# A change to a kernel

A Trainium2 kernel in raw Bass. Each change is traced through the code before it is run; then its result is given, and at the end why.

## The inputs

From the reference program:

~~~python
D_MODEL = 1024
BATCH = 1
SEQ = 1024
DEPTH = 1
N_MIXERS = 2
EPS = 1e-6
ATT_Q_HEADS = 16
ATT_KV_HEADS = 4
ATT_GROUP = ATT_Q_HEADS // ATT_KV_HEADS
ATT_HEAD_DIM = 64
WINDOW = 128
ATT_BLOCK = 128
REL_BUCKETS = 32
REL_MAX_DIST = 128
RET_HEADS = 4
RET_QK_DIM = D_MODEL // RET_HEADS
RET_V_DIM = 2 * RET_QK_DIM
RET_CHUNK = 128
ROPE_BASE = 10000.0
FFN_HIDDEN = -(-8 * D_MODEL // (3 * 256)) * 256
CHUNK = 64
N_MOD = 6
M_HEADS = 4
M_QK_DIM = 128
M_V_DIM = 256
M_QK_WIDTH = M_HEADS * M_QK_DIM
M_V_WIDTH = M_HEADS * M_V_DIM
CONV_WIDTH = 4
A_HEADS = 8
Q_LORA = 384
KV_LORA = 256
QK_NOPE = 128
QK_ROPE = 64
V_HEAD = 128
A_V_WIDTH = A_HEADS * V_HEAD
ROPE_THETA = 10000.0
Q_BLOCK = 128
N_BRANCHES = 2
IN_SIZES = (M_QK_WIDTH, M_QK_WIDTH, M_V_WIDTH, M_V_WIDTH, M_HEADS, M_HEADS,
            Q_LORA, KV_LORA, QK_ROPE, N_BRANCHES * D_MODEL)
D_IN = sum(IN_SIZES)
IN_SPLIT_POINTS = tuple(sum(IN_SIZES[:i + 1]) for i in range(len(IN_SIZES) - 1))
N_GROUPS = 4
def setup_inputs(seed=0):
    out = dict(first_inputs(seed))
    for name, value in second_inputs(seed + 1).items():
        if name != "x":
            out[name + "_2"] = value
    return out
def setup_inputs(seed=0):
    import zlib
    import numpy as np
    out = dict(_drawn_inputs(seed))
    spreads = {}
    factors = {'att_sink': 64.0,
     'mix_norm_pre': 3.931,
     'mix_norm_post': 2.864,
     'ffn_norm_pre': 2.675,
     'ffn_norm_post': 3.423,
     'mod_b_2': 3.458,
     'norm1_g_2': 8.0,
     'conv_b_2': 8.0,
     'igate_b_2': 64.0,
     'fgate_b_2': 7.545,
     'q_norm_g_2': 8.0,
     'kv_norm_g_2': 8.0,
     'w_uq_2': 3.751,
     'norm2_g_2': 5.39,
     'b_group_2': 7.762,
     'b_router_2': 8.0,
     'final_norm_g_2': 7.517}
    for name, (base, spread) in spreads.items():
        noise = np.random.default_rng([zlib.crc32(name.encode()), seed]).standard_normal(out[name].shape)
        drawn = base * np.exp(spread * noise) if base else spread * noise
        out[name] = __import__('jax').numpy.asarray(drawn.astype(out[name].dtype))
    for name, factor in factors.items():
        out[name] = (out[name] * factor).astype(out[name].dtype)
    return out
~~~

## The kernel

This version passes the check below. Parts that the changes do not touch are left out, as marked.

~~~python
from contextlib import ExitStack
import numpy as np
import concourse.bass as bass
from concourse import mybir
F32 = mybir.dt.float32
F32R = mybir.dt.float32r
I32 = mybir.dt.int32
U32 = mybir.dt.uint32
ACT = mybir.ActivationFunctionType
ALU = mybir.AluOpType
AX = mybir.AxisListType
P = 128
D = 1024
KD = D // P
S = 1024
NB = S // P
HALF = 512
EPS = 1e-6
FFN = 2816
KF = FFN // P
KIB = 1024
BASE = 16512
X_AT = BASE
A_AT = X_AT + 32 * KIB
B_AT = A_AT + 64 * KIB
W_AT = B_AT + 64 * KIB
C_AT = W_AT + 24 * KIB
FREE_AT = C_AT + 4 * KIB
# ... lines 29 to 33 left out
        self.psum = ctx.enter_context(nc.psum_tensor("psum", [P, 8, HALF], F32))
        at = C_AT
        self.ones = self.place("ones", [P, P], F32, at)
        self.ident = self.place("ident", [P, P], F32, at + 512)
        self.mod = self.place("mod", [P, 96], F32, at + 1024)
        self.gains = self.place("gains", [P, 8, KD], F32, at + 1408)
        self.act_c = self.place("act_c", [P, 2 * KD], F32, at + 1664)
        self.mod_bias = self.place("mod_bias", [P, 96], F32, at + 1792)
        self.eps = self.place("eps", [P, 1], F32, at + 2176)
        self.x = self.place("x_res", [P, KD, S], F32, X_AT)
    def place(self, name, shape, dt, at):
        return self.nc.alloc_sbuf_tensor_at(name, shape, dt, offset=at)
    def sem(self, name):
        s = self.nc.alloc_semaphore(name=name)
        self.sems.append(s)
        return s
# ... lines 50 to 53 left out
    def weights(self, name, kw, raw_at=None):
        at = W_AT if raw_at else W_AT + 8 * kw
        raw = self.place(name + "_w_raw", [P, 2, kw], F32, raw_at or W_AT)
# ... lines 57 to 61 left out
    def __init__(self, chip, name, w_dram, cond_at, mod_at, places, cols=384):
        self.chip, self.w_dram, self.cond_at, self.mod_at, self.COLS = chip, w_dram, cond_at, mod_at, cols
        self.w = (chip.place(name + "_w0", [P, self.SPLIT, self.COLS], F32, places[0]),
                  chip.place(name + "_w1", [P, KD - self.SPLIT, self.COLS], F32, places[1]))
        self.acc = chip.place(name + "_acc", [P, self.COLS], F32, FREE_AT)
        self.w_in, self.summed, self.turned = (chip.sem(f"{name}_{x}") for x in ("w_in", "summed", "turned"))
    def on_sp(self, sp, t):
        sp.wait_ge(self.summed, KD * t + KD)
        cut = self.SPLIT * self.COLS
        for w, part in zip(self.w, (slice(0, cut), slice(cut, KD * self.COLS))):
            sp.dma_start(w[:].rearrange("p k n -> p (k n)"),
                         self.w_dram[ds(t), :, part].rearrange("s p n -> p (s n)")).then_inc(self.w_in, 16)
# ... lines 74 to 98 left out
        at = self.mod_at
# ... lines 100 to 102 left out
    root, done = (chip.sem(f"{name}_{s}") for s in ("root", "done"))
    sums = chip.psum[:, bank:bank + n // HALF, :].rearrange("p h t -> p (h t)")
    def on_dve(dve):
        dve.wait_ge(root, 1)
        nc.vector.reciprocal(out[:], out[:]).then_inc(done, 1)
        dve.wait_ge(done, 1)
    def on_act(act):
        act.wait_ge(summed, 1)
        nc.scalar.activation(out[:], sums, ACT.Sqrt, scale=1.0 / width, bias=chip.eps[:, 0:1]).then_inc(root, 1)
    return on_dve, on_act
def norm_modulate(chip, name, xs, n_k, n, load_x=None, update=None, gain=None, scale_col=None, shift_col=None,
                  hi=None, lo=None, store_x=None, whole=None, beside=None):
# ... lines 115 to 123 left out
    x_in = [chip.sem(f"{name}_x_in{u}") for u in range(4)]
# ... lines 125 to 254 left out
def gemm(chip, name, w_dram, n_m, n_k, hi, lo, n, banks_read, on_act=None, on_dve=None, on_pool=None,
         on_sp=None, on_pe=None, start=None, end=None, chunks=1, raw_at=None, halves=None):
# ... lines 257 to 384 left out
def project(chip, name, w_dram, n_k, hi, lo, n, y, acc, post_gain, gate_col, chunks=1, raw_at=None, load_x=None, beside=None, halves=None):
    nc = chip.nc
    sq = [chip.place(f"{name}_sq{u}", [P, n], F32, FREE_AT + (5 + 4 * u) * KIB) for u in range(2)]
    coef = chip.place(name + "_coef", [P, KD], F32, FREE_AT + 13 * KIB + 256)
    squared, added, copied, coef_made = (chip.sem(f"{name}_{x}") for x in ("squared", "added", "copied", "coef_made"))
    x_in = chip.sem(name + "_x_in")
    def start_sp(sp):
        if load_x is not None:
            sp.dma_start(chip.x[:], load_x).then_inc(x_in, 16)
# ... lines 394 to 407 left out
    def on_act(act, j, u, sums, used, done):
        act.wait_ge(used, done)
        act.wait_ge(added, 2 * j + u + 1)
        nc.scalar.activation(sq[u][:], sums, ACT.Square).then_inc(squared, 1)
        if gate_col is None:
            nc.scalar.copy(tile_of(y, 2 * j + u), sums).then_inc(copied, 1)
        else:
            nc.scalar.activation(tile_of(y, 2 * j + u), sums, ACT.Identity, scale=coef[:, ds(2 * j + u)]).then_inc(copied, 1)
# ... lines 416 to 422 left out
    def on_dve(dve, j, u, sums, used, done):
        if beside:
            beside.on_dve(nc.vector, 2 * j + u)
        dve.wait_ge(squared, 2 * j + u + 3)
        dve.wait_ge(added, 2 * j + u + 2)
        nc.vector.tensor_tensor(acc[:], acc[:], sq[u][:], ALU.add).then_inc(added, 1)
# ... lines 429 to 446 left out
        silu_made, gated_made, hi_made, lo_made = (chip.sem(f"{nm}_{s}") for s in ("silu", "gated_", "g_hi_made", "g_lo_made"))
        def start_act(act):
            act.sem_inc(silu_made, 1)
        def on_act(act, j, u, sums, used, done):
            if u == 0:
                act.wait_ge(used, done)
                act.wait_ge(gated_made, j + 1)
                nc.scalar.activation(silu[:], sums, ACT.Silu).then_inc(silu_made, 1)
# ... lines 455 to 479 left out
def token_major(chip, pe, a_hi, a_lo, w_hi, w_lo, n_k, width, before, summed, bank=0):
# ... lines 481 to 489 left out
class BandWeights:
    KW = KD * P
    def __init__(self, chip, w_dram):
        self.nc, self.w_dram = chip.nc, w_dram
        self.raw = chip.place("ba_raw", [P, 2, self.KW], F32, B_AT + 24 * KIB)
        self.hi = chip.place("ba_w_hi", [P, 3, self.KW], F32R, W_AT)
        self.lo = chip.place("ba_w_lo", [P, 3, self.KW], F32R, W_AT + 12 * KIB)
        self.w_in = [chip.sem(f"ba_w_in{u}") for u in range(2)]
        self.hi_made, self.lo_made = chip.sem("ba_hi_made"), chip.sem("ba_lo_made")
# ... lines 499 to 509 left out
def opening(chip, A, h_hi, h_lo, v, bias, bias_table_dram, weights):
# ... lines 511 to 513 left out
    SH, SC = 0, KD
# ... lines 515 to 530 left out
    turned = chip.place("bias_turned", [P, AH, BAND], F32, B_AT + 32 * KIB)
# ... lines 532 to 535 left out
    x_in, sc_in, sh_in = ([chip.sem(f"op_{n}_in{u}") for u in range(4)] for n in ("x", "sc", "sh"))
# ... lines 537 to 707 left out
            v_.tensor_copy(bias[:], turned[:, :, ::-1]).then_inc(q["bias"], 1)
def band_attention(chip, weights, sink_dram, h_hi, h_lo, bias, v, y):
# ... lines 710 to 726 left out
    MX, NM, RS, RD = range(4)
# ... lines 728 to 737 left out
        def _(sp):
            sp.dma_start(sinks[:], sink_dram.broadcast_to([P, AH])).then_inc(sink_in, 16)
            with sp.Fori(1, AG) as g:
                for m in range(3):
                    weights.load(sp, g, m)
# ... lines 743 to 888 left out
    def __init__(self, chip, name, y, hi, lo, n_k, slot=0):
        self.nc, self.y, self.hi, self.lo, self.n_k, self.slot = chip.nc, y, hi, lo, n_k, slot
        self.hi_made, self.lo_made = chip.sem(name + "_hi_made"), chip.sem(name + "_lo_made")
    def on_act(self, act):
        for k in range(self.n_k):
            self.nc.scalar.copy(self.hi[:, k, :], self.y[:, k, :]).then_inc(self.hi_made, 1)
    def on_dve(self, dve):
        for k in range(self.n_k):
            dve.wait_ge(self.hi_made, k + 1)
            self.nc.vector.tensor_tensor(self.lo[:, k, :], self.y[:, k, :], self.hi[:, k, :].bitcast(F32),
                                         ALU.subtract).then_inc(self.lo_made, 1)
# ... lines 900 to 907 left out
    copied = chip.sem("lat_copied")
    def on_act(act, j, u, sums, used, done):
        act.wait_ge(used, done)
        nc.scalar.copy(tile_of(lat, 2 * j + u), sums).then_inc(copied, 1)
# ... lines 912 to 916 left out
    turned = chip.place("rk_turned", [P, S], F32, W_AT + 12 * KIB)
    loaded, made, folded = chip.sem("rk_loaded"), chip.sem("rk_made"), chip.sem("rk_folded")
    def on_sp(sp):
        sp.dma_start(table[:], rope_dram).then_inc(loaded, 16)
        sp.dma_start(fold[:], fold_dram).then_inc(loaded, 16)
    def on_dve(dve):
        dve.wait_ge(loaded, 32)
        nc.vector.tensor_tensor(turned[:], lat1, table[:], ALU.mult).then_inc(made, 1)
        dve.wait_ge(folded, 1)
        nc.vector.tensor_copy(key[:], chip.psum[:, 4:6, :].rearrange("p h t -> p (h t)"))
# ... lines 927 to 932 left out
def latent_attention(chip, w_dram, cq, ckv, table, key, y):
    nc = chip.nc
    WQ, WR, WK, WV, WN = 0, Q_K * P, 2 * Q_K * P, (2 * Q_K + KV_K) * P, (2 * Q_K + 2 * KV_K) * P
    raw = chip.place("la_raw", [P, WN], F32, W_AT)
# ... lines 937 to 950 left out
    MX, NM, RS, RD = range(4)
# ... lines 952 to 956 left out
    def two(b):
        return chip.psum[:, b:b + 2, :].rearrange("p h t -> p (h t)")
    with nc.Block() as block:
        @block.sync
        def _(sp):
            with sp.Fori(0, MH) as h:
                sp.wait_ge(lo_made, h + 1)
                sp.dma_start(raw[:], w_dram[ds(h), :, :].rearrange("h p n -> p (h n)")).then_inc(w_in, 16)
        @block.gpsimd
        def _(pool):
            pool.sem_inc(lo_made, 1)
            with pool.Fori(0, MH) as h:
                pool.wait_ge(hi_made, h + 1)
                nc.gpsimd.tensor_tensor(w_lo[:], raw[:], w_hi[:].bitcast(F32), ALU.subtract).then_inc(lo_made, 1)
# ... lines 971 to 1097 left out
XH, XV, TAPS = 4, 2, 4
def gate_rows(chip, gates, bias_dram, rows_dram, g_cols):
    nc = chip.nc
    r = chip.place("gr_rows", [XH, 7, S], F32, B_AT)
    bias = chip.place("gr_bias", [XH, 2], F32, FREE_AT)
    ONE, LI, F, T, B, G, M = range(7)
    g_blocks = chip.place("gr_blocks", [XH * NB, P], F32, FREE_AT + KIB)
    loaded, step, stored, g_in, g_turned = (chip.sem("gr_" + s) for s in ("loaded", "step", "stored", "g_in", "g_turned"))
    with nc.Block() as block:
        @block.sync
        def _(sp):
            sp.dma_start(bias[:], bias_dram).then_inc(loaded, 16)
            sp.wait_ge(step, 14)
            for i, row in enumerate((M, T, G)):
                sp.dma_start(rows_dram[i, :, :], r[:, row, :]).then_inc(stored, 16)
            sp.wait_ge(stored, 48)
            sp.dma_start(g_blocks[:], rows_dram[2, :, :].rearrange("h (n p) -> (h n) p", p=P)).then_inc(g_in, 16)
        @block.tensor
        def _(pe):
            pe.wait_ge(g_in, 16)
            nc.tensor.transpose(chip.psum[:, 0, 0:XH * NB], g_blocks[:], chip.ident[0:XH * NB, 0:XH * NB]).then_inc(g_turned, 1)
# ... lines 1119 to 1150 left out
def mlstm(chip, w_dram, wv_dram, conv_dram, rows_dram, g_cols, h_hi, h_lo, y):
    nc = chip.nc
    KW, VW, NT = KD * P, XV * P, 4
# ... lines 1154 to 1156 left out
    raw = chip.place("ml_raw", [P, 2, KW], F32, X_AT + 4 * KIB)
# ... lines 1158 to 1188 left out
    def two(b):
        return chip.psum[:, b:b + 2, :].rearrange("p h t -> p (h t)")
# ... lines 1191 to 1394 left out
def merge(chip, name, w_dram, h, branch, out, part_dram, last, halves):
    nc = chip.nc
    th = chip.place(name + "_th", [P, S], F32, FREE_AT)
    mix = chip.place(name + "_mix", [P, 2, S], F32, FREE_AT + 4 * KIB)
    part = chip.place(name + "_part", [P, S], F32, FREE_AT + 12 * KIB)
    th_made, mixed, part_in, stored, added = (chip.sem(f"{name}_{x}") for x in ("th_made", "mixed", "part_in", "stored", "added"))
# ... lines 1401 to 1412 left out
    def on_dve(dve, j, u, sums, used, done):
# ... lines 1414 to 1431 left out
    def start_sp(sp):
        if not last:
            sp.sem_inc(stored, 16)
# ... lines 1435 to 1440 left out
def gated_output(chip, w_dram, hi, lo, gate_col, load_x, halves):
# ... lines 1442 to 1444 left out
    sq = [chip.place(f"go_sq{u}", [P, S], F32, FREE_AT + (8 + 4 * u) * KIB) for u in range(2)]
    halved, added, squared, summed = (chip.sem("go_" + x) for x in ("halved", "added", "squared", "summed"))
    x_in = [chip.sem(f"go_x_in{u}") for u in range(2)]
    def start_sp(sp):
        for u in range(2):
            sp.sem_inc(x_in[u], 16)
    def on_sp(sp, j, u):
        m = 2 * j + u
        sp.wait_ge(halves.lo_made, m + 1)
        sp.wait_ge(x_in[u], 16 * j + 16)
        sp.dma_start(tile_of(chip.x, m), load_x[:, ds(m), :].rearrange("p m t -> p (m t)")).then_inc(x_in[u], 16)
    def start_act(act):
        act.sem_inc(summed, 1)
    def on_act(act, j, u, sums, used, done):
        act.wait_ge(added, 2 * j + u + 3)
        act.wait_ge(summed, 2 * j + u + 1)
        nc.scalar.activation(sq[u][:], tile_of(chip.x, 2 * j + u), ACT.Square).then_inc(squared, 1)
# ... lines 1462 to 1467 left out
    def on_dve(dve, j, u, sums, used, done):
# ... lines 1469 to 1473 left out
        dve.wait_ge(summed, 2 * j + u + 1)
        nc.vector.tensor_tensor(acc[:], acc[:], sq[1 - u][:], ALU.add).then_inc(summed, 1)
    gemm(chip, "go", w_dram, KD, KD, hi, lo, S, lambda pe, j, u: pe.wait_ge(added, 2 * j + u + 1),
         on_act=on_act, on_dve=on_dve, on_sp=on_sp, start={"act": start_act, "dve": start_dve, "sp": start_sp}, halves=halves)
    return acc, sq[1]
G, EPG, TOPK, DE = 4, 8, 2, 256
NE = G * EPG
N_MORE = (TOPK * S - NE) // P
# ... lines 1482 to 1489 stand in the diff
    rstd = chip.place("n3_rstd", [P, S], F32, W_AT + 12 * KIB)
    wr = chip.place("ro_wr", [P, KD, N_OUT], F32, W_AT)
    br = chip.place("ro_br", [N_OUT, 1], F32, W_AT + 2 * KIB)
    coef = chip.place("n3_coef", [P, KD], F32, W_AT + 2 * KIB + 64)
    at = W_AT + 3 * KIB
    s8 = chip.place("ro_s8", [P, 16, NB], F32, at)
    g4 = chip.place("ro_g4", [P, 3, NB, G], F32, at + KIB)
    e8 = chip.place("ro_e8", [P, 5, NB, EPG], F32, at + 2 * KIB)
# ... lines 1498 to 1504 stand in the diff
    both = chip.place("ro_both", [P, TOPK, NB, NE], F32, FREE_AT + 9 * KIB)
    blk = chip.place("ro_blk", [P, N_MORE, NE], F32, FREE_AT + 11 * KIB)
# ... lines 1507 to 1510 left out
    at = FREE_AT + 16 * KIB
    iota = chip.place("ro_iota", [P, P], F32, at)
    upper = chip.place("ro_upper", [P, P], F32, at + 512)
    tok = chip.place("ro_tok", [P, TOPK, NB], F32, at + KIB)
    row = chip.place("ro_row", [P, 1], F32, at + KIB + 64)
# ... lines 1516 to 1526 stand in the diff
    def two(b):
        return chip.psum[:, b:b + 2, :].rearrange("p h t -> p (h t)")
# ... lines 1529 to 1532 left out
    with nc.Block() as block:
        @block.sync
        def _(sp):
            sp.dma_start(wr[:].rearrange("p k n -> p (k n)"), wr_dram).then_inc(q["small_in"], 16)
            sp.dma_start(br[:], br_dram).then_inc(q["small_in"], 16)
# ... lines 1538 to 1552 stand in the diff
                nc.gpsimd.iota(tok[:, c, :], pattern=[[TOPK * P, NB]], base=c - TOPK * S, channel_multiplier=TOPK,
# ... lines 1554 to 1561 left out
            pool.wait_ge(q["bits"], 7)
# ... lines 1563 to 1569 stand in the diff
                if t >= 2:
                    pe.wait_ge(q["copied"], t - 1)
# ... lines 1572 to 1575 left out
                mm.then_inc(q["turned"], 1)
            for n in range(2):
# ... lines 1578 to 1586 stand in the diff
                    mm = nc.tensor.matmul(chip.psum[0:N_OUT, 2 + n, :], wr[:, k, :], half(h[:, k, :], n),
# ... lines 1588 to 1593 left out
            mm.then_inc(q["logits"], 1)
# ... lines 1595 to 1614 left out
        def _(act):
            def copy(t):
                act.wait_ge(q["turned"], t + 1)
                i = t - NB
                if i >= 2:
                    act.wait_ge(t_stored[i % 2], 16 * (i // 2))
                nc.scalar.copy(x_tm[:, t, :] if t < NB else tm[:, i % 2, :], two(4 + 2 * (t % 2))).then_inc(q["copied"], 1)
            def whole(n):
                for k in range(KD):
                    act.wait_ge(q["t"], KD * n + k + 1)
                    nc.scalar.activation(half(h[:, k, :], n), tt[k % 4][:], ACT.Identity, scale=coef[:, k:k + 1],
                                         bias=chip.mod[:, shift_col + k:shift_col + k + 1]).then_inc(q["whole"], 1)
            nc.scalar.activation(warm[:], chip.ones[:, 0:1], ACT.Sqrt)
            for n in range(2):
                act.wait_ge(q["summed"], n + 1)
                nc.scalar.activation(half(rstd, n), chip.psum[:, n, :], ACT.Sqrt, scale=1.0 / D, bias=chip.eps[:, 0:1])\
# ... lines 1631 to 1636 stand in the diff
                copy(t)
            whole(1)
            act.wait_ge(q["small_in"], 32)
            for n in range(2):
                act.wait_ge(q["product"], n + 1)
                nc.scalar.activation(half(lgt, n), chip.psum[0:N_OUT, 2 + n, :], ACT.Identity, bias=br[:, 0:1]).then_inc(q["lgt"], 1)
# ... lines 1643 to 1645 left out
            nc.scalar.activation(g4[:, 1, :, :], g4[:, 0, :, :], ACT.Exp).then_inc(q["exps"], 1)
            nc.scalar.activation(s8[:, 7, :], s8[:, 6, :], ACT.Exp).then_inc(q["exps"], 1)
        @block.vector
        def _(dve):
            n_links = [0]
            def link(instruction):
                n_links[0] += 1
                instruction.then_inc(q["link"], 1)
# ... lines 1654 to 1659 stand in the diff
                dve.wait_ge(q["rstd"], n + 1)
                for k in range(KD):
                    if KD * n + k >= 4:
                        dve.wait_ge(q["whole"], KD * n + k - 3)
# ... lines 1664 to 1690 left out
            v.tensor_tensor(m, o32[:, 0, :, :], o32[:, 1, :, :], ALU.add).then_inc(q["m_made"], 1)
# ... lines 1692 to 1697 left out
            v.tensor_tensor(o32[:, 3, :, :], csum[:].rearrange("p e t -> p t e"), m, ALU.subtract).then_inc(q["before"], 1)
# ... lines 1699 to 1701 left out
            dve.sem_inc(q["exps"], 1)
# ... lines 1703 to 1722 left out
            link(v.tensor_reduce(slot[:], both[:].rearrange("p c t e -> p (c t) e"), axis=AX.X, op=ALU.add))
            link(v.tensor_copy(slot_i[:, 0, :], slot[:]))
# ... lines 1725 to 1731 stand in the diff
                link(v.tensor_tensor(of_blk[:, js, :], iota[:, 0:N_BLK].rearrange("p (o n) -> p o n", o=1).broadcast_to(wide),
# ... lines 1733 to 1735 left out
                v.tensor_tensor(of_blk[:, js, :], of_blk[:, js, :], col(tok[:, c, :]).broadcast_to(wide),
                                ALU.mult).then_inc(q["hot"], 1)
# ... lines 1738 to 1741 left out
            v.tensor_copy(more_rows[:], blk_e[:, 1, :])
# ... lines 1743 to 1755 stand in the diff
        order.append(more)
        more += 1
        for _ in range(2):
# ... lines 1759 to 1762 left out
class ExpertWeights:
    CH, GC, DC = 1024, 4, 2
    def __init__(self, chip, gu_dram, d_dram):
# ... lines 1766 to 1768 left out
        self.d_raw = [chip.place(f"ex_d_raw{u}", [P, self.DC * self.CH], F32, at)
                      for u, at in enumerate((A_AT + 48 * KIB, B_AT + 48 * KIB, B_AT + 16 * KIB))]
# ... lines 1771 to 1777 stand in the diff
            engine.wait_ge(more, 16 * (e - NE + 1))
        else:
            engine.wait_ge(own[i % 3], 16 * sum(k % 3 == i % 3 and self.order[k] < NE for k in range(i + 1)))
# ... lines 1781 to 1784 left out
    def load_more_g(self, pool, i, rows):
        pool.indirect_dma_start(out=self.g_raw[i % 3][:], out_offset=None, in_=self.gu_dram[:, :],
                                in_offset=bass.IndirectOffsetOnAxis(ap=rows, axis=0),
                                bounds_check=NE * P - 1, oob_is_err=False).then_inc(self.more_g_in, 16)
    def load_more_d(self, pool, i, rows):
# ... lines 1790 to 1796 stand in the diff
    LAST = N_BLK - 1
# ... lines 1798 to 1804 left out
    sil = chip.place("ex_silu", [P, DE], F32, FREE_AT + 8 * KIB)
    a_tm = chip.place("ex_a", [P, DE], F32, FREE_AT + 9 * KIB)
# ... lines 1807 to 1815 stand in the diff
    def flat(t, i):
# ... lines 1817 to 1826 left out
            engine.wait_ge(q["d_lo_made"], DC * (i - 2))
# ... lines 1828 to 1833 stand in the diff
                    raw.load_g(sp, i, order[i])
# ... lines 1835 to 1856 stand in the diff
                if i + 3 <= LAST and order[i + 3] >= NE:
# ... lines 1858 to 1865 left out
                    store(i - 1)
# ... lines 1867 to 1872 stand in the diff
                pe.wait_ge(x_in[i % 3], 16 * (i // 3 + 1))
# ... lines 1874 to 1878 left out
                mm.then_inc(q["x_turned"], 1)
# ... lines 1880 to 1894 left out
            def down(i):
# ... lines 1896 to 1899 left out
                for n in range(DC):
# ... lines 1901 to 1905 left out
                    mm.then_inc(q["d_used"], 1)
            def turn_a(i):
                pe.wait_ge(q["a_made"], i + 1)
                for n in range(DC):
# ... lines 1910 to 1915 stand in the diff
                if i >= 1:
# ... lines 1917 to 1922 left out
        def _(act):
# ... lines 1924 to 1972 left out
                    copy_out(i - 1)
# ... lines 1974 to 1979 stand in the diff
                dve.wait_ge(q["g_hi_made"], GC * i + n + 1)
# ... lines 1981 to 1989 left out
            def split_a(i):
                dve.wait_ge(q["a_hi_made"], i + 1)
                nc.vector.tensor_tensor(a_lo[:, i % 2, :], psum_a(i), a_hi[:, i % 2, :].bitcast(F32),
                                        ALU.subtract).then_inc(q["a_lo_made"], 1)
            def gated(i):
# ... lines 1995 to 2004 stand in the diff
                    split_a(i - 1)
# ... lines 2006 to 2013 left out
                    split_g(i + 1, 3)
# ... lines 2015 to 2107 stand in the diff
        low = 32 * KIB
        bias_rows = nc.dram_tensor("bias_rows", [AH, HALF], F32).ap()
        x_mid = nc.dram_tensor("x_mid", [P, KD, S], F32).ap()
# ... lines 2111 to 2117 stand in the diff
        h = pair("h1", A_AT)
        bias = chip.place("bias", [P, AH, BAND], F32, X_AT)
# ... lines 2120 to 2161 left out
        squares = gated_output(chip, A["w_out"], merged_s[0], merged_s[1], 64, x_mid,
                     halves=Halves(chip, "me_s", merged, merged_s[0], merged_s[1], KD))
# ... lines 2164 to 2180 stand in the diff
        return w.reshape(chunks, n_k, P, n_m, P).transpose(3, 0, 2, 1, 4).reshape(n_m * chunks, P, n_k * P)
# ... lines 2182 to 2224 left out
    gains = [columns(I[k][0]) for k in ("mix_norm_pre", "mix_norm_post", "ffn_norm_pre", "ffn_norm_post",
# ... lines 2226 to 2246 left out
        "w_route": row_tiles(np.concatenate([I["w_group_2"][0], I["w_router_2"][0]], 1)),
# ... lines 2248 to 2265 left out
~~~

## The check

Each version is built for the chip and then run in the instruction-level simulator with its race detector on. The run must end, and the outputs must be finite and agree with the reference within bounds. A version can fail by a data race, a semaphore race, a deadlock, NaN or inf, wrong values, a read of memory that it has not written, or a refusal by the build. The simulator fills memory that was never written with NaN and refuses most reads of bytes that still belong to an earlier tile. The race detector takes semaphore waits and drains, with what follows from them, as order. Queue order serves between TensorE's matmuls and transposes, except in the row-tile case below; on another engine it does not order a compute instruction's write after an earlier compute instruction's read, whatever the distance. It also counts as data races, when nothing orders them, two engines on one PSUM bank and 32-partition quadrant, reads included; two matmuls from different row tiles of one tiling mode into one bank and quadrant; and two Pool instructions in which different Q7 cores both read or both write the same 16 partitions, the cores being counted from each operand's start partition. A wait on an engine's compute instruction covers its earlier compute instructions. Most reads of SBUF or PSUM bytes last written under another tensor's name are refused, padding included.

## Change 1, to the kernel above

~~~diff
--- before.py
+++ after.py
@@ -1482,8 +1482,8 @@
 N_BLK = NE + N_MORE
 N_OUT = G + NE
 FAR = 1000.0
-def norm_route(chip, gain, scale_col, shift_col, wr_dram, br_dram, h, h_tm_dram, x_tm, weights, more_rows, place_ids, token_ids,
-               xg, raw, squares):
+def norm_route(chip, gain, scale_col, shift_col, wr_dram, br_dram, h, h_tm_dram, x_tm, slot_w, more_rows, token_ids,
+               xg, raw, squares, sums_dram, gate_col, gate_r, weights, in_blk, of_blk):
     nc = chip.nc
     x = chip.x
     tt = [chip.place(f"n3_t{u}", [P, HALF], F32, B_AT + (56 + 2 * u) * KIB) for u in range(4)]
@@ -1498,7 +1498,7 @@
     prod = chip.place("ro_prod", [P, NB, G, EPG], F32, at + 4 * KIB)
     lgt = chip.place("ro_logits_t", [N_OUT, S], F32, W_AT + 8 * KIB)
     o32 = chip.place("ro_o32", [P, 6, NB, NE], F32, FREE_AT)
-    c32 = chip.place("ro_c32", [P, 5, NE], F32, FREE_AT + 6 * KIB)
+    c32 = chip.place("ro_c32", [P, 5, NE], F32, FREE_AT + 14 * KIB)
     n32 = chip.place("ro_n32", [P, 2, NE], I32, FREE_AT + 6 * KIB + 640)
     keep = chip.place("ro_keep", [P, NE, NB], F32, FREE_AT + 7 * KIB)
     csum = chip.place("ro_csum", [P, NE, NB], F32, FREE_AT + 8 * KIB)
@@ -1516,11 +1516,13 @@
     own = chip.place("ro_own", [P, NE], F32, at + KIB + 128)
     beyond = chip.place("ro_beyond", [P, NE], F32, at + KIB + 256)
     warm = chip.place("ro_warm", [P, 1], F32, at + KIB + 384)
-    in_blk = chip.place("ro_in_blk", [P, TOPK * NB, P], F32, X_AT)
-    of_blk = chip.place("ro_of_blk", [P, TOPK * NB, N_BLK], F32, X_AT + 8 * KIB)
+    place_ids = chip.place("ro_place", [P, N_BLK], I32, at + KIB + 480)
+    zero = chip.place("ro_zero", [P, D // 4], F32, at + 2 * KIB)
+    diag = xg[2][:].rearrange("p (k t) -> p k t", k=KD)
     tm = chip.place("ro_tm", [P, 2, D], F32, X_AT + 16 * KIB)
     names = ("small_in", "bits", "coef", "summed", "root", "rstd", "t", "whole", "product", "lgt",
-             "logits", "turned", "copied", "exps", "link", "m_made", "before", "ranked", "hot", "placed")
+             "logits", "turned", "copied", "exps", "link", "m_made", "before", "ranked", "hot", "placed",
+             "zero_made", "zeroed", "cleared", "ids", "diag_made", "spread", "gate_made")
     q = {n: chip.sem("ro_" + n) for n in names}
     t_stored = [chip.sem(f"ro_t_stored{u}") for u in range(2)]
     GL, EL = slice(0, G), slice(G, N_OUT)
@@ -1538,15 +1540,19 @@
             for i in range(2):
                 raw.load_g(sp, i, i)
                 raw.load_d(sp, i, i)
+            sp.wait_ge(q["zero_made"], 1)
+            for c in range(4):
+                sp.dma_start(sums_dram[:, c * (D // 4):(c + 1) * (D // 4)].rearrange("(i p) d -> p i d", p=P),
+                             zero[:].rearrange("p (o d) -> p o d", o=1).broadcast_to([P, NB, D // 4])).then_inc(q["zeroed"], 16)
             for i in range(NB):
                 sp.wait_ge(q["copied"], NB + i + 1)
                 sp.dma_start(h_tm_dram[i * P:(i + 1) * P, :], tm[:, i % 2, :]).then_inc(t_stored[i % 2], 16)
             raw.load_g(sp, 2, 2)
             raw.load_d(sp, 2, 2)
-            for u in range(2):
-                sp.wait_ge(t_stored[u], 16 * NB // 2)
+            sp.wait_ge(q["zeroed"], 64)
         @block.gpsimd
         def _(pool):
+            nc.gpsimd.memset(zero[:], 0.0).then_inc(q["zero_made"], 1)
             nc.gpsimd.iota(iota[:], pattern=[[1, P]], base=0, channel_multiplier=0,
                            allow_small_or_imprecise_dtypes=True).then_inc(q["bits"], 1)
             for c in range(TOPK):
@@ -1563,7 +1569,15 @@
             nc.gpsimd.affine_select(out=upper[:], in_=upper[:], compare_op=ALU.is_gt, fill=0.0, base=0,
                                     pattern=[[1, P]], channel_multiplier=-1).then_inc(q["bits"], 1)
             for u in range(3):
-                nc.gpsimd.memset(xg[u][:], 0.0)
+                if u == 2:
+                    pool.wait_ge(q["spread"], 1)
+                nc.gpsimd.memset(xg[u][:], 0.0).then_inc(q["cleared"], 1)
+            pool.wait_ge(q["cleared"], 3)
+            pool.wait_ge(q["ids"], 2)
+            for u in range(2):
+                pool.wait_ge(t_stored[u], 16 * NB // 2)
+            for i in range(3):
+                raw.gather(nc.gpsimd, i, xg, h_tm_dram, token_ids)
         @block.tensor
         def _(pe):
             def turn(t):
@@ -1578,9 +1592,15 @@
                 nc.tensor.matmul(chip.psum[:, n, :], chip.ones[:], half(squares[0], n), start=True, stop=False)
                 nc.tensor.matmul(chip.psum[:, n, :], chip.ones[:], half(squares[1], n), start=False, stop=True)\
                     .then_inc(q["summed"], 1)
+            pe.wait_ge(q["diag_made"], 1)
+            for n in range(2):
+                mm = nc.tensor.matmul(chip.psum[:, 2 + n, :], chip.ones[:], diag[:, 4 * n:4 * n + 4, :].rearrange("p k t -> p (k t)"),
+                                      start=True, stop=True)
+            mm.then_inc(q["spread"], 1)
             for t in range(4):
                 turn(t)
             pe.wait_ge(q["small_in"], 32)
+            pe.wait_ge(q["gate_made"], 1)
             for n in range(2):
                 for k in range(KD):
                     pe.wait_ge(q["whole"], KD * n + k + 1)
@@ -1631,6 +1651,8 @@
                     .then_inc(q["root"], 1)
             for t in range(2):
                 copy(t)
+            act.wait_ge(q["spread"], 1)
+            nc.scalar.copy(gate_r[:], two(2)).then_inc(q["gate_made"], 1)
             act.wait_ge(q["coef"], 1)
             whole(0)
             for t in range(2, 4):
@@ -1654,6 +1676,9 @@
                 dve.wait_ge(q["link"], n_links[0])
             v = nc.vector
             v.scalar_tensor_tensor(coef[:], chip.mod[:, scale_col:scale_col + KD], 1.0, gain, ALU.add, ALU.mult).then_inc(q["coef"], 1)
+            v.tensor_tensor(diag, chip.ident[:].rearrange("p (o t) -> p o t", o=1).broadcast_to([P, KD, P]),
+                            chip.mod[:, gate_col:gate_col + KD].rearrange("p (k o) -> p k o", o=1).broadcast_to([P, KD, P]),
+                            ALU.mult).then_inc(q["diag_made"], 1)
             for n in range(2):
                 dve.wait_ge(q["root"], n + 1)
                 v.reciprocal(half(rstd, n), half(rstd, n)).then_inc(q["rstd"], 1)
@@ -1725,7 +1750,6 @@
             link(v.tensor_scalar(slot_i[:, 1, :], slot_i[:, 0, :], 7, None, ALU.logical_shift_right))
             link(v.tensor_scalar(slot_i[:, 2, :], slot_i[:, 0, :], P - 1, None, ALU.bitwise_and))
             link(v.tensor_copy(slot_f[:], slot_i[:, 1:3, :]))
-            dve.wait_ge(q["turned"], NB)
             for c in range(TOPK):
                 js = slice(c * NB, (c + 1) * NB)
                 wide = [P, NB, N_BLK]
@@ -1743,13 +1767,13 @@
             dve.wait_ge(q["exps"], 3)
             link(v.tensor_reduce(s8[:, 3, :], g4[:, 1, :, :], axis=AX.X, op=ALU.add))
             link(v.scalar_tensor_tensor(s8[:, 4, :], s8[:, 7, :], 1.0, s8[:, 3, :], ALU.add, ALU.mult))
-            link(v.reciprocal(s8[:, 5, :], s8[:, 4, :]))
-            link(v.tensor_copy(weights[:, :, 0], s8[:, 5, :]))
-            v.tensor_tensor(weights[:, :, 1], s8[:, 5, :], s8[:, 7, :], ALU.mult)
+            link(v.reciprocal(weights[:, 0, :], s8[:, 4, :]))
+            link(v.tensor_tensor(weights[:, 1, :], weights[:, 0, :], s8[:, 7, :], ALU.mult))
             dve.wait_ge(q["placed"], 1)
-            link(v.tensor_scalar(of_blk[:, 0, :], chip.psum[:, 3, 0:N_BLK], float(TOPK * S), None, ALU.add))
-            link(v.tensor_copy(place_ids[:], of_blk[:, 0, :]))
-            v.tensor_scalar(token_ids[:], place_ids[:], 1, None, ALU.logical_shift_right)
+            link(v.tensor_scalar(blk[:, 0:2, :].rearrange("p b e -> p (b e)")[:, 0:N_BLK], chip.psum[:, 3, 0:N_BLK], float(TOPK * S), None, ALU.add))
+            v.tensor_copy(place_ids[:], blk[:, 0:2, :].rearrange("p b e -> p (b e)")[:, 0:N_BLK]).then_inc(q["ids"], 1)
+            dve.wait_ge(q["ids"], 1)
+            v.tensor_scalar(token_ids[:], place_ids[:], 1, None, ALU.logical_shift_right).then_inc(q["ids"], 1)
 def expert_order():
     order, own, more = [0, 1, 2], 3, NE
     while len(order) < N_BLK:
@@ -1771,7 +1795,12 @@
         self.g_in = [chip.sem(f"ex_g_in{u}") for u in range(3)]
         self.d_in = [chip.sem(f"ex_d_in{u}") for u in range(3)]
         self.more_g_in, self.more_d_in = chip.sem("ex_more_g_in"), chip.sem("ex_more_d_in")
+        self.x_in = [chip.sem(f"ex_x_in{u}") for u in range(3)]
         self.order = expert_order()
+    def gather(self, pool, i, xg, h_tm_dram, token_ids):
+        pool.indirect_dma_start(out=xg[i % 3][:], out_offset=None, in_=h_tm_dram[:, :],
+                                in_offset=bass.IndirectOffsetOnAxis(ap=token_ids[:, self.order[i]:self.order[i] + 1], axis=0),
+                                bounds_check=S - 1, oob_is_err=False).then_inc(self.x_in[i % 3], 16)
     def wait_in(self, engine, i, own, more):
         e = self.order[i]
         if e >= NE:
@@ -1790,7 +1819,7 @@
         pool.indirect_dma_start(out=self.d_raw[i % 3][:], out_offset=None, in_=self.d_dram[:, :],
                                 in_offset=bass.IndirectOffsetOnAxis(ap=rows, axis=0),
                                 bounds_check=NE * P - 1, oob_is_err=False).then_inc(self.more_d_in, 16)
-def experts(chip, raw, xg, h_tm_dram, out_dram, more_rows, place_ids, token_ids):
+def experts(chip, raw, xg, h_tm_dram, sums_dram, more_rows, token_ids, slot_w, weights, in_blk, of_blk, combine):
     nc = chip.nc
     CH, GC, DC = raw.CH, raw.GC, raw.DC
     order = raw.order
@@ -1807,9 +1836,11 @@
     a_hi = chip.place("ex_a_hi", [P, 2, DE], F32R, FREE_AT + 10 * KIB)
     a_lo = chip.place("ex_a_lo", [P, 2, DE], F32R, FREE_AT + 12 * KIB)
     names = ("x_turned", "x_hi_made", "x_lo_made", "g_hi_made", "g_lo_made", "g_used", "d_hi_made", "d_lo_made",
-             "d_used", "silu_made", "a_made", "a_turned", "a_hi_made", "a_lo_made", "o_made")
+             "d_used", "silu_made", "a_made", "a_turned", "a_hi_made", "a_lo_made", "o_made",
+             "hot", "weighed")
     q = {n: chip.sem("ex_" + n) for n in names}
-    x_in = [chip.sem(f"ex_x_in{u}") for u in range(3)]
+    x_in = raw.x_in
+    of_blk_w = chip.place("ex_of_blk_w", [P, TOPK * NB, N_BLK], F32, FREE_AT + 8 * KIB)
     stored = [chip.sem(f"ex_stored{u}") for u in range(2)]
     def cols(t, c):
         return t[:, c * CH:(c + 1) * CH]
@@ -1828,6 +1859,7 @@
     with nc.Block() as block:
         @block.sync
         def _(sp):
+            combine.start_sp(sp)
             for i in range(3, N_BLK + 1):
                 if i < N_BLK and order[i] < NE:
                     g_free(sp, i)
@@ -1835,22 +1867,20 @@
                 if i >= 4 and order[i - 1] < NE:
                     d_free(sp, i - 1)
                     raw.load_d(sp, i - 1, order[i - 1])
+            combine.on_sp(sp)
         @block.gpsimd
         def _(pool):
             def gather(i):
-                if i >= 3:
-                    pool.wait_ge(q["x_turned"], i - 2)
-                nc.gpsimd.indirect_dma_start(out=xg[i % 3][:], out_offset=None, in_=h_tm_dram[:, :],
-                                             in_offset=bass.IndirectOffsetOnAxis(ap=token_ids[:, order[i]:order[i] + 1], axis=0),
-                                             bounds_check=S - 1, oob_is_err=False).then_inc(x_in[i % 3], 16)
+                pool.wait_ge(q["x_turned"], i - 2)
+                raw.gather(nc.gpsimd, i, xg, h_tm_dram, token_ids)
             def store(i):
                 pool.wait_ge(q["o_made"], i + 1)
-                nc.gpsimd.indirect_dma_start(out=out_dram[:, :],
-                                             out_offset=bass.IndirectOffsetOnAxis(ap=place_ids[:, order[i]:order[i] + 1], axis=0),
-                                             in_=o[:, i % 2, :], in_offset=None,
-                                             bounds_check=TOPK * S - 1, oob_is_err=False).then_inc(stored[i % 2], 16)
-            for i in range(3):
-                gather(i)
+                if i >= 1:
+                    pool.wait_ge(stored[1 - i % 2], 16 * ((i + 1) // 2))
+                nc.gpsimd.indirect_dma_start(out=sums_dram[:, :],
+                                             out_offset=bass.IndirectOffsetOnAxis(ap=token_ids[:, order[i]:order[i] + 1], axis=0),
+                                             in_=o[:, i % 2, :], in_offset=None, bounds_check=S - 1, oob_is_err=False,
+                                             compute_op=ALU.add).then_inc(stored[i % 2], 16)
             for i in range(N_BLK):
                 if i + 3 <= LAST:
                     gather(i + 3)
@@ -1867,6 +1897,7 @@
             store(LAST)
             pool.wait_ge(stored[0], 16 * ((N_BLK + 1) // 2))
             pool.wait_ge(stored[1], 16 * (N_BLK // 2))
+            pool.sem_inc(combine.ready, 1)
         @block.tensor
         def _(pe):
             def turn_x(i):
@@ -1910,6 +1941,11 @@
                     mm = nc.tensor.transpose(psum_a(i)[:, n * P:(n + 1) * P], a_tm[:, n * P:(n + 1) * P], chip.ident[:])
                 mm.then_inc(q["a_turned"], 1)
             turn_x(0)
+            pe.wait_ge(q["hot"], 1)
+            for i in range(TOPK * NB):
+                mm = nc.tensor.matmul(chip.psum[:, 7, 0:N_BLK], in_blk[:, i, :], of_blk_w[:, i, :],
+                                      start=(i == 0), stop=(i == TOPK * NB - 1))
+            mm.then_inc(q["weighed"], 1)
             turn_x(1)
             for i in range(N_BLK):
                 gate_up(i)
@@ -1974,6 +2010,7 @@
             split_a(LAST)
             split_d(LAST, 1)
             copy_out(LAST)
+            combine.on_act(act)
         @block.vector
         def _(dve):
             def split_g(i, n):
@@ -1995,10 +2032,18 @@
                 dve.wait_ge(q["silu_made"], i + 1)
                 if i >= 1:
                     dve.wait_ge(q["a_turned"], i)
-                nc.vector.tensor_tensor(a_tm[:], chip.psum[:, i % 2, DE:2 * DE], sil[:], ALU.mult).then_inc(q["a_made"], 1)
+                nc.vector.scalar_tensor_tensor(a_tm[:], chip.psum[:, i % 2, DE:2 * DE], slot_w[:, order[i]:order[i] + 1], sil[:],
+                                               ALU.mult, ALU.mult).then_inc(q["a_made"], 1)
+            nc.vector.scalar_tensor_tensor(of_blk_w[:], of_blk[:], 0.0, weights[:].rearrange("p c t -> p (c t)")
+                                           .rearrange("p (t o) -> p t o", o=1).broadcast_to([P, TOPK * NB, N_BLK]),
+                                           ALU.is_lt, ALU.mult).then_inc(q["hot"], 1)
             for n in range(GC):
                 split_g(0, n)
+            dve.wait_ge(q["hot"], 1)
             split_x(0)
+            dve.wait_ge(q["weighed"], 1)
+            nc.vector.tensor_copy(slot_w[:], chip.psum[:, 7, 0:N_BLK]).then_inc(q["weighed"], 1)
+            dve.wait_ge(q["weighed"], 2)
             for i in range(N_BLK):
                 more = i < LAST
                 if i >= 1:
@@ -2015,93 +2060,70 @@
                 split_d(i, 0)
             split_a(LAST)
             split_d(LAST, 1)
-def combine(chip, x_tm, weights, outs_dram, gate_col, final_dram, out_dram):
-    nc = chip.nc
-    gate_r = chip.place("co_gate", [P, D], F32, X_AT)
-    fin_r = chip.place("co_final", [P, D], F32, X_AT + 4 * KIB)
-    diag = chip.place("co_diag", [P, KD, P], F32, X_AT + 8 * KIB)
-    e = chip.place("co_e", [P, 2, TOPK, D], F32, X_AT + 12 * KIB)
-    mixed = chip.place("co_mixed", [P, 2, D], F32, B_AT)
-    y = chip.place("co_y", [P, 2, D], F32, B_AT + 8 * KIB)
-    sq = chip.place("co_sq", [P, D], F32, B_AT + 16 * KIB)
-    st = chip.place("co_stats", [P, 4, NB], F32, B_AT + 20 * KIB)
-    names = ("fin_in", "diag", "spread", "gate_made", "link", "summed", "var", "root", "made")
-    q = {n: chip.sem("co_" + n) for n in names}
-    e_in = [chip.sem(f"co_e_in{u}") for u in range(2)]
-    out_done = [chip.sem(f"co_out{u}") for u in range(2)]
-    with nc.Block() as block:
-        @block.sync
-        def _(sp):
-            sp.dma_start(fin_r[:], final_dram.broadcast_to([P, D])).then_inc(q["fin_in"], 16)
-            for i in range(NB):
-                sp.wait_ge(q["made"], i + 1)
-                sp.dma_start(out_dram[i * P:(i + 1) * P, :], y[:, i % 2, :]).then_inc(out_done[i % 2], 16)
-            for u in range(2):
-                sp.wait_ge(out_done[u], 16 * NB // 2)
-        @block.tensor
-        def _(pe):
-            pe.wait_ge(q["diag"], 1)
-            for h in range(2):
-                mm = nc.tensor.matmul(chip.psum[:, h, :], chip.ones[:], diag[:, 4 * h:4 * h + 4, :].rearrange("p k q -> p (k q)"),
-                                      start=True, stop=True)
-            mm.then_inc(q["spread"], 1)
-        @block.gpsimd
-        def _(pool):
-            for i in range(NB):
-                if i >= 2:
-                    pool.wait_ge(q["link"], 4 * (i - 1))
-                pool.dma_start(e[:, i % 2, :, :].rearrange("p c d -> p (c d)"),
-                               outs_dram[i * TOPK * P:(i + 1) * TOPK * P, :].rearrange("(p c) d -> p (c d)", c=TOPK))\
-                    .then_inc(e_in[i % 2], 16)
-        @block.scalar
-        def _(act):
-            for i in range(NB):
-                act.wait_ge(q["link"], 4 * i + 4)
-                if i >= 1:
-                    act.wait_ge(q["root"], 2 * i)
-                nc.scalar.activation(sq[:], mixed[:, i % 2, :], ACT.Square, accum_out=st[:, 0, i:i + 1]).then_inc(q["summed"], 1)
-                act.wait_ge(q["var"], 2 * i + 1)
-                nc.scalar.activation(st[:, 2, i:i + 1], st[:, 1, i:i + 1], ACT.Sqrt).then_inc(q["root"], 2)
-        @block.vector
-        def _(dve):
-            nc.vector.tensor_tensor(diag[:], chip.ident[:].rearrange("p (o q) -> p o q", o=1).broadcast_to([P, KD, P]),
-                                    chip.mod[:, gate_col:gate_col + KD].rearrange("p (k o) -> p k o", o=1).broadcast_to([P, KD, P]),
-                                    ALU.mult).then_inc(q["diag"], 1)
-            dve.wait_ge(q["spread"], 1)
-            nc.vector.tensor_copy(gate_r[:], chip.psum[:, 0:2, :].rearrange("p h t -> p (h t)")).then_inc(q["gate_made"], 1)
-            dve.wait_ge(q["gate_made"], 1)
-            dve.wait_ge(q["fin_in"], 16)
-            v = nc.vector
-            n_links = [0]
-            def link(instruction):
-                n_links[0] += 1
-                instruction.then_inc(q["link"], 1)
-                dve.wait_ge(q["link"], n_links[0])
-            def mix(i):
-                u = i % 2
-                dve.wait_ge(e_in[u], 16 * (i // 2) + 16)
-                if i >= 2:
-                    dve.wait_ge(q["made"], i - 1)
-                m = mixed[:, u, :]
-                link(v.tensor_scalar(m, e[:, u, 0, :], weights[:, i, 0:1], None, ALU.mult))
-                link(v.scalar_tensor_tensor(m, e[:, u, 1, :], weights[:, i, 1:2], m, ALU.mult, ALU.add))
-                link(v.tensor_tensor(m, m, gate_r[:], ALU.mult))
-                link(v.tensor_tensor(m, m, x_tm[:, i, :], ALU.add))
-            def finish(i):
-                u = i % 2
-                dve.wait_ge(q["summed"], i + 1)
-                v.tensor_scalar(st[:, 1, i:i + 1], st[:, 0, i:i + 1], 1.0 / D, EPS, ALU.mult, ALU.add).then_inc(q["var"], 1)
-                dve.wait_ge(q["root"], 2 * i + 2)
-                v.reciprocal(st[:, 3, i:i + 1], st[:, 2, i:i + 1]).then_inc(q["var"], 1)
-                dve.wait_ge(q["var"], 2 * i + 2)
-                if i >= 2:
-                    dve.wait_ge(out_done[u], 16 * (i // 2))
-                v.scalar_tensor_tensor(y[:, u, :], mixed[:, u, :], st[:, 3, i:i + 1], fin_r[:], ALU.mult, ALU.mult).then_inc(q["made"], 1)
-            mix(0)
-            for i in range(NB):
-                if i + 1 < NB:
-                    mix(i + 1)
-                finish(i)
+            combine.on_dve(dve)
+class Combine:
+    def __init__(self, chip, x_tm, gate_r, sums_dram, final_dram, out_dram):
+        self.chip, self.x_tm, self.gate_r, self.sums_dram, self.final_dram, self.out_dram = \
+            chip, x_tm, gate_r, sums_dram, final_dram, out_dram
+        self.fin_r = chip.place("co_final", [P, D], F32, FREE_AT + 14 * KIB)
+        self.e = chip.place("co_e", [P, NB, D], F32, B_AT + 24 * KIB)
+        self.mixed = chip.place("co_mixed", [P, 2, D], F32, B_AT)
+        self.y = chip.place("co_y", [P, 2, D], F32, B_AT + 8 * KIB)
+        self.sq = chip.place("co_sq", [P, D], F32, B_AT + 16 * KIB)
+        self.st = chip.place("co_stats", [P, 4, NB], F32, B_AT + 20 * KIB)
+        self.warm = chip.place("co_warm", [P, 1], F32, B_AT + 21 * KIB)
+        self.fin_in, self.ready, self.link, self.summed, self.var, self.root, self.made = \
+            (chip.sem("co_" + n) for n in ("fin_in", "ready", "link", "summed", "var", "root", "made"))
+        self.e_in = [chip.sem(f"co_e_in{i}") for i in range(NB)]
+        self.out_done = [chip.sem(f"co_out{u}") for u in range(2)]
+    def start_sp(self, sp):
+        sp.dma_start(self.fin_r[:], self.final_dram.broadcast_to([P, D])).then_inc(self.fin_in, 16)
+    def on_sp(self, sp):
+        sp.wait_ge(self.ready, 1)
+        for i in range(NB):
+            sp.dma_start(self.e[:, i, :], self.sums_dram[i * P:(i + 1) * P, :]).then_inc(self.e_in[i], 16)
+        for i in range(NB):
+            sp.wait_ge(self.made, i + 1)
+            sp.dma_start(self.out_dram[i * P:(i + 1) * P, :], self.y[:, i % 2, :]).then_inc(self.out_done[i % 2], 16)
+        for u in range(2):
+            sp.wait_ge(self.out_done[u], 16 * NB // 2)
+    def on_act(self, act):
+        nc, st = self.chip.nc, self.st
+        nc.scalar.activation(self.warm[:], self.chip.ones[:, 0:1], ACT.Sqrt)
+        for i in range(NB):
+            act.wait_ge(self.link, 2 * i + 2)
+            if i >= 1:
+                act.wait_ge(self.root, 2 * i)
+            nc.scalar.activation(self.sq[:], self.mixed[:, i % 2, :], ACT.Square, accum_out=st[:, 0, i:i + 1]).then_inc(self.summed, 1)
+            act.wait_ge(self.summed, i + 1)
+            nc.scalar.activation(st[:, 2, i:i + 1], st[:, 0, i:i + 1], ACT.Sqrt, scale=1.0 / D, bias=self.chip.eps[:, 0:1])\
+                .then_inc(self.root, 2)
+    def on_dve(self, dve):
+        v, st = self.chip.nc.vector, self.st
+        def mix(i):
+            dve.wait_ge(self.e_in[i], 16)
+            if i >= 2:
+                dve.wait_ge(self.made, i - 1)
+            m = self.mixed[:, i % 2, :]
+            v.tensor_tensor(m, self.e[:, i, :], self.gate_r[:], ALU.mult).then_inc(self.link, 1)
+            dve.wait_ge(self.link, 2 * i + 1)
+            v.tensor_tensor(m, m, self.x_tm[:, i, :], ALU.add).then_inc(self.link, 1)
+            dve.wait_ge(self.link, 2 * i + 2)
+        def finish(i):
+            u = i % 2
+            dve.wait_ge(self.root, 2 * i + 2)
+            v.reciprocal(st[:, 3, i:i + 1], st[:, 2, i:i + 1]).then_inc(self.var, 1)
+            dve.wait_ge(self.var, i + 1)
+            if i >= 2:
+                dve.wait_ge(self.out_done[u], 16 * (i // 2))
+            v.scalar_tensor_tensor(self.y[:, u, :], self.mixed[:, u, :], st[:, 3, i:i + 1], self.fin_r[:], ALU.mult, ALU.mult)\
+                .then_inc(self.made, 1)
+        mix(0)
+        dve.wait_ge(self.fin_in, 16)
+        for i in range(NB):
+            if i + 1 < NB:
+                mix(i + 1)
+            finish(i)
 def two_blocks(nc, A):
     with ExitStack() as ctx:
         chip = Chip(nc, ctx)
@@ -2111,7 +2133,7 @@
         part = nc.dram_tensor("merged_part", [KD, P, S], F32).ap()
         decay_rows = nc.dram_tensor("decay_rows", [3, XH, S], F32).ap()
         h_tm = nc.dram_tensor("h_token_major", [S, D], F32).ap()
-        outs = nc.dram_tensor("expert_out", [TOPK * S, D], F32).ap()
+        sums = nc.dram_tensor("expert_sums", [S, D], F32).ap()
         x_view = A["xT"].rearrange("(k p) t -> p k t", p=P)
         def pair(name, at):
             return (chip.place(name + "_hi", [P, KD, S], F32R, at), chip.place(name + "_lo", [P, KD, S], F32R, at + low))
@@ -2164,17 +2186,20 @@
         chip.renew_semaphores()
         whole = chip.place("h3", [P, KD, S], F32, B_AT)
         x_tm = chip.place("x_tm", [P, NB, D], F32, A_AT)
-        weights = chip.place("route_weights", [P, NB, TOPK], F32, A_AT + 60 * KIB)
-        more_rows = chip.place("more_rows", [P, N_MORE], I32, A_AT + 60 * KIB + 64)
-        place_ids = chip.place("place_ids", [P, N_BLK], I32, A_AT + 61 * KIB)
-        token_ids = chip.place("token_ids", [P, N_BLK], I32, A_AT + 61 * KIB + 256)
+        more_rows = chip.place("more_rows", [P, N_MORE], I32, C_AT + 2304)
+        slot_w = chip.place("slot_weights", [P, N_BLK], F32, C_AT + 2304 + 64)
+        token_ids = chip.place("token_ids", [P, N_BLK], I32, C_AT + 2304 + 256)
+        weights = chip.place("route_weights", [P, TOPK, NB], F32, C_AT + 2304 + 448)
+        in_blk = chip.place("in_blk", [P, TOPK * NB, P], F32, FREE_AT)
+        of_blk = chip.place("of_blk", [P, TOPK * NB, N_BLK], F32, W_AT + 8 * KIB)
+        gate_r = chip.place("gate_row", [P, D], F32, A_AT + 60 * KIB)
         raw = ExpertWeights(chip, A["w_experts_gu"], A["w_experts_d"])
         xg = [chip.place(f"ex_xg{u}", [P, D], F32, at)
               for u, at in enumerate((W_AT + 16 * KIB, W_AT + 20 * KIB, A_AT + 56 * KIB))]
-        norm_route(chip, chip.gains[:, 5, :], 80, 72, A["w_route"], A["b_route"], whole, h_tm, x_tm, weights, more_rows,
-                   place_ids, token_ids, xg, raw, squares)
-        experts(chip, raw, xg, h_tm, outs, more_rows, place_ids, token_ids)
-        combine(chip, x_tm, weights, outs, 88, A["final_gain"], A["out"])
+        norm_route(chip, chip.gains[:, 5, :], 80, 72, A["w_route"], A["b_route"], whole, h_tm, x_tm, slot_w, more_rows,
+                   token_ids, xg, raw, squares, sums, 88, gate_r, weights, in_blk, of_blk)
+        experts(chip, raw, xg, h_tm, sums, more_rows, token_ids, slot_w, weights, in_blk, of_blk,
+                Combine(chip, x_tm, gate_r, sums, A["final_gain"], A["out"]))
 def layouts(I):
     def feature_tiles(w, chunks=1):
         n_k, n_m = w.shape[0] // P // chunks, w.shape[1] // P
~~~

### Trace

**Step 1. The diff, in order.**
1. `norm_route` takes new arguments.
2. `c32` moves from FREE_AT+6K to FREE_AT+14K.
3. `place_ids` becomes local at FREE_AT+17K+480. New `zero` is at FREE_AT+18K and `diag` is a view of `xg[2]`. `in_blk` and `of_blk` leave X_AT, and seven semaphores are added.
4. SP zeroes `sums_dram` in four DMAs. The `t_stored` waits go to Pool.
5. Pool clears `zero`, orders the `xg` memsets and issues three gathers.
6. PE spreads the gate row into banks 2 and 3, and ACT copies it to `gate_r`.
7. DVE builds `diag`, and `wait_ge(q["turned"], NB)` goes.
8. `weights` becomes [P, 2, 8], and `blk` serves as scratch for the ids.
9. Experts: token-indexed accumulating stores, `of_blk_w`, a weight matmul in bank 7, `slot_w` in `a_tm`.
10. `combine` becomes a class that runs inside the experts block. Small tensors move to C_AT.

**Step 2. Space.** N_MORE = 2016 // 128 = 15 and N_BLK = 47. FREE_AT = 16512 + 188·1024 = 209024. `zero` ends at 209024 + 19·1024 = 228480, below 224 KiB = 229376. `place_ids` takes 188 bytes from 480 and ends at 668, before `zero`. In C_AT: `more_rows` 2304–2364, `slot_w` 2368–2556, `token_ids` 2560–2748, `weights` 2752–2816, all past `eps` (2180) and below 4096. Fits.

**Step 3. Overlaps in norm_route.** `in_blk` (8 KiB at FREE_AT) covers `o32`, `n32` and `keep`. It is written after `slot_f`, behind several `link` waits, when the slot numbers already exist. `c32` at 14K lies in `squares[1]` (12K–16K), which PE reads for `summed`; the printed ranking work follows that on DVE. `of_blk` (3008 bytes at W_AT+8K) covers `lgt`, whose reader is PE before `logits`. Lines 1507–1510 place further small tensors out of sight, so a clash with 14K cannot be checked.

**Step 4. The removed `turned` wait.** It kept X_AT from being overwritten while PE transposed x. Neither tensor is in X_AT now. `tm` still is, and its ACT copy waits `turned` ≥ 9. Nothing else depended on it.

**Step 5. Gate row.** DVE writes `diag` and increments `diag_made`. PE waits for 1, writes banks 2 and 3, and increments `spread`. ACT waits `spread`, copies `two(2)` to `gate_r` and increments `gate_made`. PE waits for that before the router product in banks 2 and 3. The transposes use banks 4–7. Could this lock up? ACT does copy(0) and copy(1) first, which need `turned` 1 and 2. PE issues those after `spread` without needing `gate_made`. No cycle. Gate column 88+k and partition t land at column 128k+t, as `D` requires. Pool clears `xg[2]` only after `spread`.

**Step 6. Zeroing and early gathers.** The four DMAs make `zeroed` 64, and SP waits for 64 before the block ends, so no accumulate meets an unzeroed row. Pool waits `cleared` 3, `ids` 2 and both `t_stored` at 64 (four stores each) before gathering. Its `h_tm` reads and `xg` writes are ordered. `ids` is 1 after `place_ids`; DVE waits for it, then 2 after `token_ids`. The `blk` scratch write comes after linked instructions that cover the earlier DVE reads. An empty slot gives 2048 >> 1 = 1024, above `S - 1`, so it is skipped.

**Step 7. Weights.** `tok` = c − 2048 + 256t + 2p, at most −1 for c=1, t=7, p=127. So `of_blk < 0` marks exactly the hot entries. The c·8+t index matches `weights` flattened as (c t). Column `order[i]` of `slot_w` is then that block's weight. A scale on the hidden row commutes with the down product. `scalar_tensor_tensor` takes one PSUM tensor, `psum[:, i % 2, ...]`, and one SBUF tensor: legal, since the Trainium skill's PSUM page allows VectorE at most one tensor input from PSUM.

**Step 8. `of_blk_w` and bank 7.** `of_blk_w` spans FREE_AT+8K to about +11K, over `sil`, `a_tm` and `a_hi`. PE reads it before `gate_up(0)`, whose result ACT needs for `sil`. Closed by PE order. `in_blk` likewise is read before any `o` can exist. DVE waits `hot` before `split_x(0)`, so an `x_lo` over `of_blk` would be safe. For bank 7, PE writes, DVE waits `weighed` 1, copies and waits 2. Does `turn_x(1)`, issued right after, touch bank 7? The bank choices of `turn_x` and `psum_a` are left out. Gate banks are 0 and 1; outputs and turned x take two banks each, which leaves two for `psum_a`. If 7 belongs to `psum_a(1)`, `a_made` 2 comes after the copy. This stays a residual risk.

**Step 9. Accumulating stores.** `store(1)` waits `stored[0]` ≥ 16, `store(2)` waits `stored[1]` ≥ 16, `store(3)` waits `stored[0]` ≥ 32, and `store(46)` waits `stored[1]` ≥ 16·23 = 368. Each is met only by full completion of store i−1. That is what the Trainium skill's DMA page asks of an accumulate beside another write to the same bytes. The same page demands unique indices within one DMA: a block serves one expert, and a token picks an expert once. The issue is on Pool, fp32 to fp32, which is legal. At the end 384 and 368 are awaited, then `ready`.

**Step 10. Combine.** `e` (B_AT+24K to 56K) is loaded after `ready`, which follows the last output and so all raw reads. `warm` at B_AT+21K lies in `d_raw[2]`, last used by i=44; `copy_out(LAST)` rests on PE work that needed every `d` split. `fin_r` (FREE_AT+14K to 18K) lies past `a_lo` and over tensors dead since the previous block.
- i=0: `link` 2, `summed` 1, `root` 2, `var` 1, `made` 1.
- i=2: `mix` waits `made` 1, `finish` waits `out_done[0]` 16.
- i=7: `made` 6 before the mix, `out_done[1]` 48, `made` 8; SP ends on 64 and 64.

ACT's read of `mixed` precedes `root`, which DVE awaited before `made`. `sq` is rewritten only after `root` 2i. All ordered.

**Step 11. Forecast.** No printed line yields a fault. The riskiest new access is the accumulating scatter, closed by `pool.wait_ge(stored[1 - i % 2], 16 * ((i + 1) // 2))`. What remains is unseen: bank 7 under `turn_x`, and the tensors near FREE_AT+14K. The version is expected to pass.

Verdict before the run: it passes the check (chance of passing: 80 in 100).

### Result

The version passed the check. It also gave the right result on a Trainium2 chip.

## Why change 1 passed

A near version failed with a data race:

~~~text
RaceCondition: Single-core race (core 0)
READ(gate_row_11008) without proper synchronization with prior op WRITE(co_e_11601) that updates co_e_in7 to 16, but this READ only waited on co_e_in7 >= 0 since its last clear or decrement (23 increments before that are not counted). The prior op is SDMA packets on HWDGE queue of SP (qSPDynamicHW) engines 0,1,2,3,4,5,6,7,8,9,10,11,12,13,14,15 (#397 on engine 0).
[cut]
~~~

From that version to this one:

~~~diff
--- before.py
+++ after.py
@@ -2067,5 +2067,5 @@
             chip, x_tm, gate_r, sums_dram, final_dram, out_dram
         self.fin_r = chip.place("co_final", [P, D], F32, FREE_AT + 14 * KIB)
-        self.e = chip.place("co_e", [P, NB, D], F32, A_AT + 32 * KIB)
+        self.e = chip.place("co_e", [P, NB, D], F32, B_AT + 24 * KIB)
         self.mixed = chip.place("co_mixed", [P, 2, D], F32, B_AT)
         self.y = chip.place("co_y", [P, 2, D], F32, B_AT + 8 * KIB)
~~~

The close spot is where `co_e` lives. `gate_r` is placed at `A_AT + 60 * KIB` and fills 4 KiB. Every `mix(i)` reads it: `v.tensor_tensor(m, self.e[:, i, :], self.gate_r[:], ALU.mult)`. `e` is eight rows of 4 KiB, and SP issues all eight loads after `ready` with no wait between them.

In the near version `e` began at `A_AT + 32 * KIB`, so row 7 covered A_AT+60K to 64K, exactly the gate row. Of the load semaphores, `mix(i)` waits only for `e_in[i]`, so a mix before the last reads the gate while row 7 may be landing. The message says this: a READ of `gate_row` against a WRITE of `co_e` that raises `co_e_in7` to 16, with only `co_e_in7 >= 0` waited on. The message does not number the mix; likely an early one. Waiting would not have saved the gate values either, since row 7 replaces them.

The line `self.e = chip.place("co_e", [P, NB, D], F32, B_AT + 24 * KIB)` puts the rows at B_AT+24K to 56K. They are clear of `gate_r`, of `x_tm` (A_AT to +32K) and of `mixed`, `y`, `sq`, `st` and `warm`. The range covers `d_raw[1]` at B_AT+48K, whose last use is i=46; `ready` comes after `store(LAST)` has completed. The rule comes from the message and the addresses in the code: a DMA write over bytes another engine reads needs an order between the two, such as a wait on that DMA's semaphore before the read or a wait for the read before the DMA is issued, or other bytes.

The trace in hindsight. The forecast was right. Step 10 came nearest to deciding it: it set `e` at "B_AT+24K to 56K" behind `ready`, but it never compared that range with `gate_r` at A_AT+60K, the tensor at risk. Recounted: FREE_AT 209024, end of `zero` 228480, `tok` at most −1, store waits 16, 16, 32 and 368, final waits 384 and 368, `out_done` 48 and 64. Steps 3 and 8 left doubts on unprinted lines: the small tensors near FREE_AT+14K, and bank 7 under `turn_x`, where the share of banks was a guess. The clean run settles both for the checker.

To carry over. When a change turns a two-slot buffer into one row per tile and loads all rows ahead, add up its whole span in bytes and compare it with every tensor that the consuming loop still reads, above all constants placed at the top of the same region.
